# Moving the copies of the two smaller dilated caches from the prompt stick-breaking stage to the GpSimd queue of the tail stage

A Trainium2 kernel in raw Bass, reviewed for correctness before it was run.

## The reference

~~~python
import jax, jax.numpy as jnp
from jax import lax
import numpy as np
D_MODEL = 1024
BATCH = 1
SEQ = 1024
DEPTH = 1
DEC_BATCH = 8
DEC_SEQ = 8
PAST_LEN = 4096
PAGE_SIZE = 128
HEAD_DIM = 64
DILATED_GROUPS = ((128, 1), (512, 4), (2048, 16))
N_GROUPS = 3
H_A = 4
H_B = 4
D_A = N_GROUPS * H_A * HEAD_DIM
D_A_OUT = H_A * HEAD_DIM
D_B = H_B * HEAD_DIM
D_FF = 2816
CONV_W = 3
ROPE_THETA = 10000.0
EPS = 1e-6
Q_BLOCK = 128
SB_BIAS_INIT = -8.0
D_IN = 3 * D_A + 3 * D_B + 2 * D_MODEL
SPLITS = (D_A, 2 * D_A, 3 * D_A, 3 * D_A + D_B, 3 * D_A + 2 * D_B, 3 * D_A + 3 * D_B)
kernel_name = "hybrid_dilated_stickbreak_decoder_step"
def rmsnorm(x, g):
    xf = x.astype(jnp.float32)
    y = xf * lax.rsqrt(jnp.mean(xf * xf, axis=-1, keepdims=True) + EPS)
    return (y * g.astype(jnp.float32)).astype(x.dtype)
def rope(x, pos):
    half = HEAD_DIM // 2
    inv = ROPE_THETA ** (-jnp.arange(half, dtype=jnp.float32) / half)
    ang = pos.astype(jnp.float32)[:, None] * inv[None, :]
    cos = jnp.cos(ang)[:, None, :]
    sin = jnp.sin(ang)[:, None, :]
    xf = x.astype(jnp.float32)
    x1, x2 = xf[..., :half], xf[..., half:]
    return jnp.concatenate([x1 * cos - x2 * sin, x2 * cos + x1 * sin], axis=-1).astype(x.dtype)
def in_projection(x, pos, norm_g, w_in, b_gate):
    B, S, _ = x.shape
    h = rmsnorm(x, norm_g)
    z = h @ w_in
    qa, ka, va, qb, kb, vb, g = jnp.split(z, SPLITS, axis=-1)
    heads_a = (B, S, N_GROUPS * H_A, HEAD_DIM)
    qa = rope(qa.reshape(heads_a), pos).reshape(B, S, N_GROUPS, H_A, HEAD_DIM)
    ka = rope(ka.reshape(heads_a), pos).reshape(B, S, N_GROUPS, H_A, HEAD_DIM)
    va = va.reshape(B, S, N_GROUPS, H_A, HEAD_DIM)
    heads_b = (B, S, H_B, HEAD_DIM)
    qb, kb, vb = qb.reshape(heads_b), kb.reshape(heads_b), vb.reshape(heads_b)
    gate = jax.nn.sigmoid(g + b_gate).reshape(B, S, 2, D_MODEL)
    return qa, ka, va, qb, kb, vb, gate
def dilated_block(q, q_idx, k, v, window, dilation):
    n_keys = window // dilation + 1
    offs = jnp.arange(n_keys, dtype=jnp.int32) * dilation
    idx = q_idx[:, None] - offs[None, :]
    valid = idx >= 0
    idx_c = jnp.maximum(idx, 0)
    kg = k[:, idx_c]
    vg = v[:, idx_c]
    s = jnp.einsum('bqhd,bqjhd->bhqj', q, kg).astype(jnp.float32) * (HEAD_DIM ** -0.5)
    s = jnp.where(valid[None, None], s, -jnp.inf)
    lse = jax.nn.logsumexp(s, axis=-1)
    p = jnp.exp(s - lse[..., None])
    o = jnp.einsum('bhqj,bqjhd->bqhd', p.astype(v.dtype), vg)
    return o, lse.transpose(0, 2, 1)
def dilated_mixture(q, groups):
    outs, lses = [], []
    for g, (window, dilation) in enumerate(DILATED_GROUPS):
        k, v, q_idx = groups[g]
        o, lse = dilated_block(q[:, :, g], q_idx, k, v, window, dilation)
        outs.append(o)
        lses.append(lse)
    w = jax.nn.softmax(jnp.stack(lses, axis=0), axis=0)
    o = jnp.einsum('gbqh,gbqhd->bqhd', w.astype(outs[0].dtype), jnp.stack(outs, axis=0))
    B, Q = q.shape[:2]
    return o.reshape(B, Q, D_A_OUT)
def stick_breaking_block(q, q_pos, k, v, k_pos, sb_bias):
    z = jnp.einsum('bqhd,blhd->bhql', q, k).astype(jnp.float32) * (HEAD_DIM ** -0.5)
    z = z + sb_bias.astype(jnp.float32)[None, :, None, None]
    mask = (k_pos[None, :] < q_pos[:, None])[None, None]
    log_1m = jnp.where(mask, jax.nn.log_sigmoid(-z), 0.0)
    suffix = lax.cumsum(log_1m, axis=3, reverse=True) - log_1m
    a = jnp.where(mask, jnp.exp(jax.nn.log_sigmoid(z) + suffix), 0.0)
    o = jnp.einsum('bhql,blhd->bqhd', a.astype(v.dtype), v)
    B, Q = q.shape[:2]
    return o.reshape(B, Q, D_B)
def conv_ffn(h, conv_buf, w_up, conv_w, conv_b, w_down):
    u = h @ w_up
    u_ext = jnp.concatenate([conv_buf.astype(u.dtype), u], axis=1)
    S = u.shape[1]
    c = conv_b + conv_w[0] * u_ext[:, 0:S]
    for i in range(1, CONV_W):
        c = c + conv_w[i] * u_ext[:, i:i + S]
    a, b = jnp.split(c, 2, axis=-1)
    return (jax.nn.gelu(a) * b) @ w_down, u_ext[:, -(CONV_W - 1):]
def finish_block(x, o_a, o_b, gate, conv_buf, lw):
    (norm1_g, w_in, b_gate, w_proj_a, w_proj_b, w_o, norm2_g, w_up, conv_w, conv_b, w_down,
     sb_bias) = lw
    m = gate[:, :, 0] * (o_a @ w_proj_a) + gate[:, :, 1] * (o_b @ w_proj_b)
    x = x + m @ w_o
    f, new_conv = conv_ffn(rmsnorm(x, norm2_g), conv_buf, w_up, conv_w, conv_b, w_down)
    return x + f, new_conv
def prompt_layer(x, lw):
    B, S, _ = x.shape
    sb_bias = lw[11]
    pos = jnp.arange(S, dtype=jnp.int32)
    qa, ka, va, qb, kb, vb, gate = in_projection(x, pos, lw[0], lw[1], lw[2])
    nb = S // Q_BLOCK
    pos_blocks = pos.reshape(nb, Q_BLOCK)
    qa_blocks = qa.reshape(B, nb, Q_BLOCK, N_GROUPS, H_A, HEAD_DIM).transpose(1, 0, 2, 3, 4, 5)
    qb_blocks = qb.reshape(B, nb, Q_BLOCK, H_B, HEAD_DIM).transpose(1, 0, 2, 3, 4)
    def a_body(args):
        q_blk, q_idx = args
        return dilated_mixture(q_blk, [(ka[:, :, g], va[:, :, g], q_idx) for g in range(N_GROUPS)])
    def b_body(args):
        q_blk, q_pos = args
        return stick_breaking_block(q_blk, q_pos, kb, vb, pos, sb_bias)
    o_a = lax.map(a_body, (qa_blocks, pos_blocks)).transpose(1, 0, 2, 3).reshape(B, S, D_A_OUT)
    o_b = lax.map(b_body, (qb_blocks, pos_blocks)).transpose(1, 0, 2, 3).reshape(B, S, D_B)
    conv0 = jnp.zeros((B, CONV_W - 1, 2 * D_FF), x.dtype)
    y, new_conv = finish_block(x, o_a, o_b, gate, conv0, lw)
    kv_a = jnp.stack([ka, va], axis=3)
    new_kva = [kv_a[:, S - min(w, S):, g] for g, (w, _) in enumerate(DILATED_GROUPS)]
    new_kvb = jnp.stack([kb, vb], axis=2)
    return y, new_kva, new_kvb, new_conv
def sample_layer(x, kva_bufs, kvb_pool, page_table, conv_buf, lw):
    B, Sd, _ = x.shape
    sb_bias = lw[11]
    past_len = page_table.shape[1] * PAGE_SIZE
    pos = past_len + jnp.arange(Sd, dtype=jnp.int32)
    qa, ka, va, qb, kb, vb, gate = in_projection(x, pos, lw[0], lw[1], lw[2])
    groups, new_kva = [], []
    for g in range(N_GROUPS):
        buf = kva_bufs[g]
        lg = buf.shape[1]
        new_rows = jnp.stack([ka[:, :, g], va[:, :, g]], axis=2)
        full = jnp.concatenate([buf.astype(new_rows.dtype), new_rows], axis=1)
        groups.append((full[:, :, 0], full[:, :, 1], lg + jnp.arange(Sd, dtype=jnp.int32)))
        new_kva.append(full[:, -lg:])
    o_a = dilated_mixture(qa, groups)
    past = kvb_pool[page_table].reshape(B, past_len, 2, H_B, HEAD_DIM)
    new_kvb = jnp.stack([kb, vb], axis=2)
    full_b = jnp.concatenate([past.astype(new_kvb.dtype), new_kvb], axis=1)
    k_pos = jnp.arange(past_len + Sd, dtype=jnp.int32)
    o_b = stick_breaking_block(qb, pos, full_b[:, :, 0], full_b[:, :, 1], k_pos, sb_bias)
    y, new_conv = finish_block(x, o_a, o_b, gate, conv_buf, lw)
    return y, new_kva, new_kvb, new_conv
def setup_inputs(seed: int = 0) -> dict:
    key = jax.random.key(seed)
    ks = jax.random.split(key, 24)
    f32 = jnp.float32
    def nrm(k, shape, scale):
        return jax.random.normal(k, shape, f32) * scale
    n_pages = PAST_LEN // PAGE_SIZE
    n_used = DEC_BATCH * n_pages
    n_pool = n_used + max(1, n_used // 4)
    perm = jax.random.permutation(ks[0], n_pool)
    page_table = perm[:n_used].reshape(DEC_BATCH, n_pages).astype(jnp.int32)
    win = [min(w, PAST_LEN) for (w, _) in DILATED_GROUPS]
    return {
        "x_prompt": nrm(ks[1], (BATCH, SEQ, D_MODEL), 1.0),
        "x_sample": nrm(ks[2], (DEC_BATCH, DEC_SEQ, D_MODEL), 1.0),
        "cache_kva1": nrm(ks[3], (DEPTH, DEC_BATCH, win[0], 2, H_A, HEAD_DIM), 1.0),
        "cache_kva2": nrm(ks[4], (DEPTH, DEC_BATCH, win[1], 2, H_A, HEAD_DIM), 1.0),
        "cache_kva3": nrm(ks[5], (DEPTH, DEC_BATCH, win[2], 2, H_A, HEAD_DIM), 1.0),
        "cache_kvb": nrm(ks[6], (DEPTH, n_pool, PAGE_SIZE, 2, H_B, HEAD_DIM), 1.0),
        "cache_conv": nrm(ks[7], (DEPTH, DEC_BATCH, CONV_W - 1, 2 * D_FF), 1.0),
        "page_table": page_table,
        "norm1_g": 1.0 + nrm(ks[8], (DEPTH, D_MODEL), 0.02),
        "w_in": nrm(ks[9], (DEPTH, D_MODEL, D_IN), D_MODEL ** -0.5),
        "b_gate": nrm(ks[10], (DEPTH, 2 * D_MODEL), 0.02),
        "w_proj_a": nrm(ks[11], (DEPTH, D_A_OUT, D_MODEL), D_A_OUT ** -0.5),
        "w_proj_b": nrm(ks[12], (DEPTH, D_B, D_MODEL), D_B ** -0.5),
        "w_o": nrm(ks[13], (DEPTH, D_MODEL, D_MODEL), D_MODEL ** -0.5),
        "norm2_g": 1.0 + nrm(ks[14], (DEPTH, D_MODEL), 0.02),
        "w_up": nrm(ks[15], (DEPTH, D_MODEL, 2 * D_FF), D_MODEL ** -0.5),
        "conv_w": nrm(ks[16], (DEPTH, CONV_W, 2 * D_FF), CONV_W ** -0.5),
        "conv_b": nrm(ks[17], (DEPTH, 2 * D_FF), 0.02),
        "w_down": nrm(ks[18], (DEPTH, D_FF, D_MODEL), D_FF ** -0.5),
        "sb_bias": SB_BIAS_INIT + nrm(ks[20], (DEPTH, H_B), 0.1),
        "norm_f_g": 1.0 + nrm(ks[19], (D_MODEL,), 0.02),
    }
def reference(x_prompt, x_sample, cache_kva1, cache_kva2, cache_kva3, cache_kvb, cache_conv,
              page_table, norm1_g, w_in, b_gate, w_proj_a, w_proj_b, w_o, norm2_g, w_up,
              conv_w, conv_b, w_down, sb_bias, norm_f_g):
    xp, xs = x_prompt, x_sample
    p_kva1, p_kva2, p_kva3, p_kvb, p_conv = [], [], [], [], []
    s_kva1, s_kva2, s_kva3, s_kvb, s_conv = [], [], [], [], []
    for i in range(DEPTH):
        lw = (norm1_g[i], w_in[i], b_gate[i], w_proj_a[i], w_proj_b[i], w_o[i], norm2_g[i],
              w_up[i], conv_w[i], conv_b[i], w_down[i], sb_bias[i])
        xp, kva_p, kvb_p, conv_p = prompt_layer(xp, lw)
        xs, kva_s, kvb_s, conv_s = sample_layer(
            xs, [cache_kva1[i], cache_kva2[i], cache_kva3[i]], cache_kvb[i], page_table,
            cache_conv[i], lw)
        p_kva1.append(kva_p[0]); p_kva2.append(kva_p[1]); p_kva3.append(kva_p[2])
        p_kvb.append(kvb_p); p_conv.append(conv_p)
        s_kva1.append(kva_s[0]); s_kva2.append(kva_s[1]); s_kva3.append(kva_s[2])
        s_kvb.append(kvb_s); s_conv.append(conv_s)
    y_prompt = rmsnorm(xp, norm_f_g)
    y_sample = rmsnorm(xs, norm_f_g)
    return (y_prompt, y_sample,
            jnp.stack(p_kva1), jnp.stack(p_kva2), jnp.stack(p_kva3), jnp.stack(p_kvb), jnp.stack(p_conv),
            jnp.stack(s_kva1), jnp.stack(s_kva2), jnp.stack(s_kva3), jnp.stack(s_kvb), jnp.stack(s_conv))
_drawn_inputs = setup_inputs
def setup_inputs(seed=0):
    import zlib
    import numpy as np
    out = dict(_drawn_inputs(seed))
    spreads = {}
    factors = {'cache_kvb': 25.984,
     'norm1_g': 2.986,
     'b_gate': 8.0,
     'w_proj_b': 26.384,
     'norm2_g': 2.781,
     'conv_b': 3.682,
     'sb_bias': 64.0,
     'norm_f_g': 8.059}
    for name, (base, spread) in spreads.items():
        noise = np.random.default_rng([zlib.crc32(name.encode()), seed]).standard_normal(out[name].shape)
        drawn = base * np.exp(spread * noise) if base else spread * noise
        out[name] = __import__('jax').numpy.asarray(drawn.astype(out[name].dtype))
    for name, factor in factors.items():
        out[name] = (out[name] * factor).astype(out[name].dtype)
    return out
~~~

## The kernel before

This version passed the check below.

Parts that the change does not touch are left out, as marked.

~~~python
from contextlib import ExitStack, contextmanager
import concourse.bass as bass
import numpy as np
from concourse import mybir
F32 = mybir.dt.float32
F32R = mybir.dt.float32r
I32 = mybir.dt.int32
ALU = mybir.AluOpType
ACT = mybir.ActivationFunctionType
AX = mybir.AxisListType
ds = bass.ds
P = 128
D = 1024
KD = D // P
SEQ = 1024
QT = SEQ // P
NB = 8
NS = 8
SROWS = NB * NS
ROWS = SEQ + SROWS
RT = QT + 1
HD = 64
PAST = 4096
PAGE = 128
PAGES = PAST // PAGE
NPOOL = 320
FF = 2816
FT = FF // P
ZC = 3072
WCH = 512
QA, KA, VA, QB, KB, VB = 0, 768, 1536, 2304, 2560, 2816
EPS = 1e-6
SQRT = "sqrt_and_others"
SLOTS = 4
Z_MAX = 41.0
SCALE = HD ** -0.5
BIG = -1e30
EXP_LN = "natural_log_exp_and_others"
WINDOWS = (128, 512, 2048)
DILATIONS = (1, 4, 16)
CHUNK = 364
ROWCHUNKS = ((0, CHUNK), (CHUNK, 2 * CHUNK), (2 * CHUNK, ROWS))
FRONT = 2 * CHUNK
KH, SIDE = KD // 2, ROWS // 2
PLAIN_UP = 3
UNITS = FT - PLAIN_UP
FH = FT // 2
# ... lines 48 to 53 left out
def shape_constants():
    pos = np.concatenate([np.arange(SEQ), *[np.tile(PAST + np.arange(NS), NB)] * 2]).astype(np.float32)
# ... lines 56 to 94 left out
class Store:
    def __init__(self, nc, ctx, stage):
        self.nc, self.ctx, self.stage, self.sems = nc, ctx, stage, []
    def sb(self, name, shape, dt=F32):
        return self.ctx.enter_context(self.nc.sbuf_tensor(f"{self.stage}_{name}", shape, dt))
    def psum(self, name, cols):
        return self.ctx.enter_context(self.nc.psum_tensor(f"{self.stage}_{name}", [P, cols], F32))
    def sem(self, name):
        self.sems.append(self.nc.alloc_semaphore(f"{self.stage}_{name}"))
# ... lines 104 to 119 left out
SLOT_OF = {"S1": 0, "A22": 1, "S4": 2, "A11": 4, "A12": 5, "S2": 6, "S3": 7}
USER_OF = {"A11": "P1", "A12": "P2", "S4": "P3", "A22": "P4", "S1": "P5", "S2": "P6", "S3": "P7"}
SUM_OF = {"S3": 1, "S2": 2, "S1": 3, "S4": 4}
# ... lines 123 to 129 left out
def front_stage(nc, K, a, o, hT_hi, hT_lo, zs, gs, td, copied):
    with stage(nc, "fr") as s:
        w_in, b_gate = a["w_in"], a["b_gate"]
        XS, WS = 3, 3
        words = lambda *shape: [P, *shape]
        def shared(*sets):
            got, most = [], max(sum(int(np.prod(shape[1:])) for _, shape, _ in tiles) for tiles in sets)
            for tiles in sets:
                with ExitStack() as ctx:
                    for name, shape, dt in tiles:
                        got.append(ctx.enter_context(nc.sbuf_tensor(f"fr_{name}", shape, dt)))
# ... lines 141 to 186 left out
        NZ, NU = 6, D // P
        ROPED = (2, 3, 4)
        LASTZ = NZ - 1
# ... lines 190 to 192 left out
        HC = WCH // 2
# ... lines 194 to 215 left out
        def _(sp):
# ... lines 217 to 233 left out
            for p in range(NZ):
                for at, t in enumerate(orders[p]):
# ... lines 236 to 241 left out
                    if t < QT:
                        sp.dma_start(zs[t * P:t * P + P, column[p]:column[p] + WCH], zt[:, at % 3, :]).then_inc(z_stored[at % 3], 16)
                    for h in range(2 if t == QT else 0):
                        c0 = column[p] + h * HC
                        sp.dma_start(zs[SEQ:ROWS, c0:c0 + HC], zt[h * SROWS:(h + 1) * SROWS, at % 3, 0:HC]).then_inc(z_stored[at % 3], 16)
            for s_ in range(NU):
                if s_ == 2:
# ... lines 249 to 251 left out
                    for i, c in enumerate((QA, KA)):
                        sp.dma_start(K["lead"][:, i * D:(i + 1) * D].rearrange("p (t c) -> p t c", t=4),
                                     zs[0:4 * P, c:c + 256].rearrange("(t p) c -> p t c", p=P)).then_inc(K["lead_in"], 16)
                for i in range(2):
                    sp.wait_ge(g_done, 2 * s_ + i + 1)
                    g, row = 2 * s_ + (1 - i), us[s_ % 2][:, 1 - i, :]
                    sp.dma_start(gs[g][:, 0:SEQ], row[:, SROWS // 2:SROWS // 2 + SEQ]).then_inc(g_stored[s_ % 2], 16)
                    sp.dma_start(gs[g][:, SEQ:ROWS].rearrange("p (s r) -> p s r", s=2),
                                 row.rearrange("p (s r) -> p s r", r=SROWS // 2)[:, 0::ROWS // (SROWS // 2) - 1, :]).then_inc(g_stored[s_ % 2], 16)
            sp.wait_ge(g_stored[0], 64 * (NU // 2))
        @block.gpsimd
        def _(pool):
# ... lines 264 to 268 left out
            def copy_cache(b):
                pool.dma_start(o["s3"][b, 0:WINDOWS[2] - NS, :], a["cache3"][b, NS:WINDOWS[2], :]).then_inc(copied, 16)
            for i in range(4):
                pool.dma_start(raw0[:, 2 * i:2 * i + 2, :], w_view[:, 2 * i:2 * i + 2, column[0]:column[0] + WCH]).then_inc(first_in[i], 16)
# ... lines 273 to 752 left out
            p6(0)
            p5(0)
            p7(0)
            for s_ in range(NU):
                if s_ + 1 < NU:
                    p1(s_ + 1)
                p4(s_)
                p3(s_)
                if s_ + 1 < NU:
                    p2(s_ + 1)
                    p6(s_ + 1)
                    p5(s_ + 1)
                    p7(s_ + 1)
def transposed_product(pe, out, pairs):
    for i, (lhs, rhs) in enumerate(pairs):
        for n, (a, b) in enumerate(ROWCHUNKS):
            last = pe.matmul(out[:, n * 512:n * 512 + b - a], lhs, rhs[:, a:b], start=(i == 0), stop=(i == len(pairs) - 1))
    return last
def front(banks):
    return banks[:, 0:1024].rearrange("p (n r) -> p n r", r=512)[:, :, 0:CHUNK]
def back(banks, a=FRONT, b=ROWS):
    return banks[:, 1024 + a - FRONT:1024 + b - FRONT]
def pieces(row):
    return row.rearrange("p (n r) -> p n r", r=CHUNK)
def copy_caches(pool, a, o, copied, groups):
    for g in groups:
        w = WINDOWS[g]
        for b in range(NB):
            pool.dma_start(o[f"s{g + 1}"][b, 0:w - NS, :], a[f"cache{g + 1}"][b, NS:w, :]).then_inc(copied, 16)
def copy_new_rows(eng, o, zs, copied):
    n = 0
    for g, w in enumerate(WINDOWS):
        w = min(w, SEQ)
        for part, c0 in enumerate((KA + 256 * g, VA + 256 * g)):
            cols = slice(part * 256, part * 256 + 256)
            eng.dma_start(o[f"p{g + 1}"][:, cols], zs[SEQ - w:SEQ, c0:c0 + 256]).then_inc(copied, 16)
            eng.dma_start(o[f"s{g + 1}"][:, WINDOWS[g] - NS:WINDOWS[g], cols],
                          zs[SEQ:ROWS, c0:c0 + 256].rearrange("(b i) c -> b i c", i=NS)).then_inc(copied, 16)
            n += 2
    eng.dma_start(o["pb"], zs[0:SEQ, KB:ZC]).then_inc(copied, 16)
    eng.dma_start(o["sb"], zs[SEQ:ROWS, KB:ZC]).then_inc(copied, 16)
    return n + 2
def class_tiles(rows, g, part):
    if g == 0:
        return [((slice(0, P), slice(4 * part, 4 * part + 4)), rows[512 * part:512 * part + 512].rearrange("(t p) c -> p t c", p=P))]
    if g == 1:
        by_class = rows.rearrange("(h p r) c -> r p h c", p=P, r=4)
        return [((slice(0, P), slice(2 * r, 2 * r + 2)), by_class[r]) for r in (2 * part, 2 * part + 1)]
    by_class = rows.rearrange("(i t r) c -> r i t c", t=QT, r=2)
    return [((slice(64 * part, 64 * part + 64), slice(0, QT)), by_class[part])]
def prompt_dilated_stage(nc, K, a, zs, ls, oTd):
    with stage(nc, "pd") as s:
        qrow, krow = s.sb("qrow", [P, 2, QT, 256]), s.sb("krow", [P, 2, QT, 256])
# ... lines 806 to 808 left out
        UNITS = [(g, t) for g in range(3) for t in range(QT)]
        H, N = len(UNITS), 2 * len(UNITS)
# ... lines 811 to 827 left out
        LAG = H // 2
        LOADS = [(0, 0), (0, 1), (1, None), (2, None)]
# ... lines 830 to 834 left out
        def load_rows(eng, dst, c0, row_in):
            for i, (g, part) in enumerate(LOADS):
# ... lines 837 to 841 left out
                for p in range(2) if part is None else [part]:
                    for (ps, ts), src in class_tiles(rows, g, p):
                        eng.dma_start(dst[ps, g % 2, ts, :], src).then_inc(row_in[i], 16)
        def load_values(eng, groups, landed):
            for g in groups:
                for p in range(2):
# ... lines 848 to 850 left out
        def _(sp):
# ... lines 852 to 855 left out
            sp.dma_start(K["lead"][:, 0:2 * 768].rearrange("p (t c) -> p t c", t=2),
                         zs[0:2 * P, QB:ZC].rearrange("(t p) c -> p t c", p=P)).then_inc(K["lead_in"], 16)
            for hp in range(2):
                for g in range(3):
# ... lines 860 to 868 left out
            for hp in range(2):
                sp.wait_ge(o_done, 2 * hp + 2)
                sp.dma_start(oTd[:, hp, :], oT[:, hp, :]).then_inc(K["dilated_stored"], 16)
        @block.gpsimd
        def _(pool):
# ... lines 874 to 921 left out
        def _(dve):
            dve.wait_ge(mask_in, 16)
            def scores(n):
# ... lines 925 to 935 left out
                dve.wait_ge(s_done, 2 * n + 2)
                dve.tensor_scalar(nm[:, hp, g, t, :], mx[:, hp, g, t, :], -SCALE, None, ALU.mult).then_inc(nm_done, 1)
            def log_sums(hp, g):
                dve.wait_ge(lden_done, 3 * hp + g + 1)
# ... lines 940 to 962 left out
            def scale(n):
# ... lines 964 to 966 left out
                for h in range(2):
                    x = pr[:, hp, at[u] + h * wide:at[u] + h * wide + wide]
                    dve.tensor_scalar(x, x, share[:, hp, g, t, h:h + 1], None, ALU.mult).then_inc(scaled, 1)
            def read_out(hp):
                dve.wait_ge(v_done, (hp + 1) * H)
# ... lines 972 to 1071 left out
def prompt_stick_stage(nc, K, G, a, zs, oTd, extra_pool):
    with stage(nc, "ps") as s:
# ... lines 1074 to 1094 left out
        ORDER = (0, 1, 4, 6, 7, 5, 3, 2)
        TURN_NEW, SCORE_NEW, SUM_NEW = 2, 4, 6
        PAIRS = [(qt, hp) for qt in ORDER for hp in range(2)]
        new_tiles = [range(max(ORDER[:u], default=-1) + 1, qt + 1) for u, qt in enumerate(ORDER)]
        LONG = max(p for p, (qt, _) in enumerate(PAIRS) if qt >= QT // 2)
        N = len(PAIRS)
# ... lines 1101 to 1141 left out
        def _(sp):
            sp.dma_start(own_rows[:, 0, :], zs[2 * P:3 * P, QB:ZC]).then_inc(row_in[2], 16)
            sp.dma_start(G["kt"][0:SROWS].rearrange("p u x c -> p (u x c)")[:, 0:ZC], zs[SEQ:ROWS, :]).then_inc(G["rows_in"], 16)
            for t in range(3, QT):
                sp.dma_start(own_rows[:, t - 2, :], zs[t * P:t * P + P, QB:ZC]).then_inc(row_in[t], 16)
            sp.dma_start(G["table"][:, :], a["page_table"]).then_inc(G["table_in"], 16)
            sp.wait_ge(row_in[QT - 1], 16)
# ... lines 1149 to 1152 left out
            sp.dma_start(own01[:, :], a["own01"][0:SROWS, :]).then_inc(own_in, 16)
            sp.dma_start(G["new_v"][:, :], zs[SEQ:ROWS, VB:VB + 256]).then_inc(own_in, 16)
            load_pages(sp, G, a, (0, 1), 0, 2)
            sp.wait_ge(turned, t_at[LONG, turns[LONG] - 1] + 1)
            load_pages(sp, G, a, (0, 1), 2, 3)
            sp.wait_ge(o_done, N)
            sp.dma_start(oTd[:, 2:4, :], oT[:, :, :]).then_inc(G["o_stored"], 16)
        @block.gpsimd
        def _(pool):
# ... lines 1162 to 1169 left out
        def _(act):
# ... lines 1171 to 1180 left out
            def take_odds(n):
                L = length(n // 2)
                act.wait_ge(z_done, 2 * wave_after(n // 2) + n % 2 - 1)
                act.activation(odds[:, n % 8, 0:L], odds[:, n % 8, 0:L], ACT.Exp, scale=SCALE).then_inc(odds_done, 1)
            def soften(n):
                L = length(n // 2)
# ... lines 1187 to 1190 left out
            def leave(n):
                L = length(n // 2)
# ... lines 1193 to 1235 left out
        def _(dve):
            dve.tensor_scalar(bias_z[:, :], K["bias"][:, :], 1.0 / SCALE, None, ALU.mult).then_inc(bias_done, 1)
            dve.memset(qpad[:, :, :, :], 0.0).then_inc(zeroed, 1)
            dve.wait_ge(bias_done, 1)
# ... lines 1240 to 1251 left out
            def bias_new():
                z = wave_banks(wave_after(SCORE_NEW))
                dve.wait_ge(own_in, 80)
                dve.tensor_copy(bias_c[:, :].rearrange("p (h i) -> p h i", i=NS),
                                bias4[:, :].unsqueeze(2).to_broadcast([P, 4, NS])).then_inc(c_done, 1)
                dve.tensor_scalar(G["bias_z"][:, :], G["bias"][:, :], 1.0 / SCALE, None, ALU.mult).then_inc(c_done, 1)
                dve.wait_ge(c_done, 2)
                dve.wait_ge(z_ready, wave_after(SCORE_NEW) + 1)
# ... lines 1260 to 1292 left out
            def scan(n):
                L = length(n // 2)
# ... lines 1295 to 1298 left out
            def weigh(n):
                L = length(n // 2)
# ... lines 1301 to 1453 left out
def page_group(G, k, g, n=4):
# ... lines 1455 to 1463 left out
    return G["qk"][:, t:t + n, :, :].rearrange("p t j c -> p t (j c)")
def load_pages(eng, G, a, groups, first, last, consumed=None):
    for k in range(first, last):
        u = k % SLOTS
# ... lines 1468 to 1483 left out
def sample_stage(nc, K, G, a, zs, oTd, early):
    with stage(nc, "sm") as s:
        C = 4 * NS
        HALF = PAGES // 2
        STICK = 2 * NB
        STEPS = STICK + NB
# ... lines 1490 to 1524 left out
        def _(sp):
# ... lines 1526 to 1530 left out
            for g in range(3):
                sp.dma_start(vnew[C + g * NS:C + (g + 1) * NS, :, :],
                             zs[SEQ:ROWS, VA + g * 256:VA + g * 256 + 256].rearrange("(b i) c -> i b c", i=NS)).then_inc(vnew_in, 16)
            load_pages(sp, G, a, (0, 1), 4, STEPS, v_done)
            sp.wait_ge(v_done, STEPS - 2)
            sp.wait_ge(K["dilated_stored"], 32)
            sp.wait_ge(G["o_stored"], 16)
            for half, (w, part_in) in enumerate(((a["w_proj_a"], early["first_in"]), (a["w_proj_b"], early["rest_in"]))):
                for q in range(2 * half, 2 * half + 2):
                    sp.dma_start(early["wp_raw"][:, q, :], w[q % 2 * P:q % 2 * P + P, :]).then_inc(part_in, 16)
                for q in range(2 * half, 2 * half + 2):
                    sp.dma_start(early["oT"][:, q, 0:SEQ], oTd[:, q, :]).then_inc(part_in, 16)
            sp.wait_ge(early["first_in"], 64)
            sp.wait_ge(early["rest_in"], 64)
        @block.gpsimd
        def _(pool):
# ... lines 1547 to 1558 left out
        def _(act):
            act.preload_act_table_set(EXP_LN)
            for k in range(STEPS):
# ... lines 1562 to 1585 left out
                else:
# ... lines 1587 to 1598 left out
                    act.activation(factor[:, u:u + 1], peak[:, w:w + 1], ACT.Exp).then_inc(factor_done, 1)
            act.wait_ge(early["first_in"], 64)
            for q in range(2):
                act.activation(early["wp_hi"][:, q, :], early["wp_raw"][:, q, :], ACT.Copy).then_inc(wp_hi_done, 1)
            for q in range(2):
                act.activation(early["o_hi"][:, q, 0:SEQ], early["oT"][:, q, 0:SEQ], ACT.Copy).then_inc(o_hi_done, 1)
            act.preload_act_table_set(SQRT)
            act.wait_ge(early["rest_in"], 64)
            for q in range(2, 4):
                act.activation(early["wp_hi"][:, q, :], early["wp_raw"][:, q, :], ACT.Copy).then_inc(wp_hi_done, 1)
            act.wait_ge(x_done, 4 * (2 * NB - 1))
            act.activation(early["oT"][:, 2:4, SEQ:ROWS], oT[:, :, :], ACT.Copy).then_inc(split_done, 1)
            act.wait_ge(x_done, 4 * 2 * NB)
            act.activation(early["o_hi"][:, :, SEQ:ROWS], oT_a[:, :, :], ACT.Copy).then_inc(samples_hi_done, 1)
        @block.vector
        def _(dve):
# ... lines 1615 to 1641 left out
            def maxima(k):
# ... lines 1643 to 1652 left out
                dve.wait_ge(z_done, k + 1)
                dve.tensor_scalar(nm[:, w:w + 1], mx[:, w:w + 1], -SCALE, None, ALU.mult).then_inc(nm_done, 1)
            def tops(k):
                b = k // 3
# ... lines 1657 to 1742 left out
            def rest_o(q):
                dve.wait_ge(o_hi_done, q + 1)
                dve.tensor_tensor(early["o_lo"][:, q, 0:SEQ], early["oT"][:, q, 0:SEQ], early["o_hi"][:, q, 0:SEQ].bitcast(F32),
                                  ALU.subtract).then_inc(split_done, 1)
            dve.wait_ge(early["first_in"], 64)
            rest_wp(0)
            rest_wp(1)
# ... lines 1750 to 1759 left out
        def _(pe):
# ... lines 1761 to 1834 left out
            def values(k):
# ... lines 1836 to 1850 left out
                else:
                    b = k // 3
                    if b == 0:
                        pe.wait_ge(vnew_in, 48)
                    for j, at in enumerate((lambda g: g, lambda g: 4 + 2 * g, lambda g: 5 + 2 * g)):
                        for g in range(4):
                            add(g, awT[:, u, j, C * g:C * g + C], page(k, at(g))[:, 256:512], j == 0, False)
# ... lines 1858 to 1878 left out
                for hp in range(2):
                    pe.matmul(xbank[:, hp * C:hp * C + C], out[:, 2, hp * P:hp * P + P], fold[:, :], start=True, stop=True)
                pe.matmul(xbank[:, 2 * C:3 * C], share[:, b % 2:b % 2 + 1].to_broadcast([P, P]), fold[:, :],
                          start=True, stop=True).then_inc(x_ready, 1)
            scores(0)
            pe.wait_ge(small_in, 64)
            for k in range(STEPS):
                if k + 1 < STEPS:
                    turn(k + 1)
                if is_stick(k):
                    carry(k)
                else:
                    turn_maxima(k)
                turn_weights(k)
                if k + 1 < STEPS:
                    scores(k + 1)
                if k + 1 == STEPS:
                    spread_tops(k)
                values(k)
                if k >= 3 and is_stick(k):
                    (turn_out if k % 3 == 0 else turn_out_shared)(k // 3 - 1)
                if k + 1 == STEPS:
                    turn_out(NB - 1)
            turn_out_shared(NB - 1)
def tail_stage(nc, K, a, o, zs, gs, early, x2d, fd, sd, td):
    with stage(nc, "tl") as s:
        HC = D // 2
        YS = 4
        words = lambda *shape: [P, *shape]
        def shared(*sets):
            got, most = [], max(sum(int(np.prod(shape[1:])) for _, shape, _ in tiles) for tiles in sets)
            for tiles in sets:
                with ExitStack() as ctx:
                    for name, shape, dt in tiles:
                        got.append(ctx.enter_context(nc.sbuf_tensor(f"tl_{name}", shape, dt)))
            s.sb(f"room{len(s.sems)}_{sets[0][0][0]}", [P, most])
            return got
        oT, wp_raw, wp_hi, wp_lo, o_lo, o_hi01 = (early[n] for n in ("oT", "wp_raw", "wp_hi", "wp_lo", "o_lo", "o_hi"))
        _, _, _, _, o_hi23, x2, wo1_hi, wo1_lo, X_hi, X_lo, u1, c, _, t_tmp, _, kept, y, junk, gain_f = shared(
            (("room_oT", words(4, ROWS), F32), ("room_raw", words(4, D), F32), ("room_wp", words(4, D), F32),
             ("room_o", words(2, ROWS), F32), ("o_hi23", words(2, ROWS), F32R)),
            (("x2", words(RT, D), F32), ("wo1_hi", words(KD, HC), F32R), ("wo1_lo", words(KD, HC), F32R)),
            (("X_hi", words(3, KH, SIDE), F32R), ("X_lo", words(3, KH, SIDE), F32R), ("u1", words(2, ROWS), F32),
             ("c", words(2, ROWS), F32)),
            (("room_X", words(5, KH, SIDE), F32), ("t_tmp", words(KH, SIDE), F32)),
            (("room_x2", words(RT, D), F32), ("kept", words(4, 512), F32), ("y", words(YS, D), F32), ("junk", words(D), F32),
             ("gain_f", words(D), F32)))
        o_hi = [o_hi01[:, 0, :], o_hi01[:, 1, :], o_hi23[:, 0, :], o_hi23[:, 1, :]]
        gate, part, gain, xn, u0, t_one, _, raw1, fs_raw, fs0 = shared(
# ... lines 1928 to 1974 left out
        SECOND = (QT, *range(QT))
# ... lines 1976 to 1996 left out
        TILES = (0, 1, 2, 3, QT, 4, 5, 6, 7)
        FIRST = 5
        DOWN = ("P1", "P6", "P2", "P5", "P3", "P7", "P4")
        STEPS = len(DOWN) * FH
        LEAD = 5
        NORMS = ((0, 5), (5, 6), (6, 7), (7, 8), (8, 9))
        LAST = 2 * ((UNITS - 1) % 2)
        TURNS = (2 - LAST, 3 - LAST, 6, 7, 4, 5)
        S_BANKS = (LAST, LAST + 1)
        HALF1, HALF2 = slice(SROWS // 2, SIDE), slice(SIDE, SROWS // 2 + SEQ)
        QUARTERS = {"P1": ((0, 0),), "P6": ((0, 1), (1, 0), (1, 1)), "P2": ((0, 0),), "P5": ((0, 1), (1, 1)), "P3": ((0, 1),),
                    "P7": ((1, 0), (1, 1)), "P4": ((1, 0),)}
        ADDS = [(name, r, quarter) for name in DOWN for pairs in (
            [(r, q) for r in range(4) for q in QUARTERS[name]] if name != "P6" else [(r, q) for q in QUARTERS[name] for r in range(4)],)
            for r, quarter in pairs]
        ADDED = {what: n + 1 for n, what in enumerate(ADDS)}
# ... lines 2013 to 2054 left out
        def load_samples(eng, i):
            for s_ in range(2):
                c0 = s_ * (ROWS - SROWS // 2)
                eng.dma_start(fs_raw[:, :, s_ * SROWS // 2:(s_ + 1) * SROWS // 2],
                             fd[i * FH:(i + 1) * FH, :, c0:c0 + SROWS // 2].rearrange("k p r -> p k r")).then_inc(fs_in[i], 16)
        @block.sync
        def _(sp):
# ... lines 2062 to 2070 left out
            def load_step(n):
# ... lines 2072 to 2079 left out
                if sum_no is None:
                    sp.wait_ge(f_stored, 16 * (block * FH + k + 1))
                    sp.dma_start(to[:, 0:512], fd[block * FH + k][:, HALF2 if name == "P4" else HALF1]).then_inc(landed, 16)
                else:
                    sp.wait_ge(sums_stored, 16 * (k + 1 if name == "P7" else sums_made(FH + k)))
                    sp.dma_start(to[:, 0:512], sd[sum_no, k]).then_inc(landed, 16)
                if name in ("P1", "P2", "P3"):
                    r0, c0 = (0 if name == "P1" else FH) + k, 512 if name == "P3" else 0
                    sp.dma_start(to[:, 512:1024], a["w_down"][r0 * P:r0 * P + P, c0:c0 + 512]).then_inc(landed, 16)
                else:
                    sp.dma_start(to[:, 512:1024], td[k, :, ("P6", "P5", "P4", "P7").index(name), :]).then_inc(landed, 16)
            def store(i):
                t, rows = TILES[i], rows_of(TILES[i])
                sp.wait_ge(y_done, i + 1)
                sp.dma_start(o["y"][t * P:t * P + rows, :], y[0:rows, i % YS, :]).then_inc(y_out, 16)
            for i in range(2):
                sp.dma_start(gate[:, i, :], gs[8 * i]).then_inc(g_in[i], 16)
            sp.dma_start(cw[:, :, :].rearrange("p i t -> p (i t)"), a["conv_w"]).then_inc(small_in, 16)
            sp.dma_start(cb[:, :], a["conv_b"]).then_inc(small_in, 16)
            sp.dma_start(before[:, :, :], a["cache_conv"]).then_inc(small_in, 16)
            for ct in range(1, KD):
                for i in range(2):
                    sp.wait_ge(gated, 2 * (2 * ct - 1 + i))
                    sp.dma_start(gate[:, i, :], gs[8 * i + ct]).then_inc(g_in[i], 16)
                if ct < 7:
                    load_wo(ct - 1)
# ... lines 2106 to 2117 left out
            for j in range(1, PLAIN_UP):
                sp.wait_ge(up_lo_done, j)
                load_up(j, up_raw, up_in)
            sp.wait_ge(up_lo_done, PLAIN_UP)
            load_up(PLAIN_UP, up_raw, raw_in[0])
            sp.wait_ge(t_lo_done, 4)
            load_up(PLAIN_UP + 1, raw1, raw_in[1])
            for s_ in range(2, UNITS):
                sp.wait_ge(lo_made, 7 * (s_ - 1))
                load_up(PLAIN_UP + s_, up_raws[s_ % 2], raw_in[s_ % 2])
            for n in range(STEPS):
                if n == 4:
# ... lines 2130 to 2140 left out
        def _(pool):
            def store(j):
                pool.wait_ge(f_done, j + 1)
                pool.dma_start(fd[j], c[:, 1, :]).then_inc(f_stored, 16)
            def store_difference(j):
                pool.wait_ge(sum_step, sums_made(j))
                pool.dma_start(sd[2, j], s4[:, :]).then_inc(sums_stored, 16)
            def load_sums(j):
                k = j - FH
                pool.wait_ge(sums_stored, 16 * sums_made(j - 1))
                pool.wait_ge(f_stored, 16 * (k + 1))
                pool.dma_start(sums[:, 0, :], sd[2, k]).then_inc(sums_in, 16)
                pool.dma_start(sums[:, 1, :], fd[k][:, HALF2]).then_inc(sums_in, 16)
            def store_sums(j):
                n, k = sums_made(j - 1), j - FH
                pool.wait_ge(sum_step, n + 1)
                pool.dma_start(sd[1, k], sums[:, 0, :]).then_inc(sums_stored, 16)
                pool.wait_ge(sum_step, n + 2)
                pool.dma_start(sd[0, k], sums[:, 1, :]).then_inc(sums_stored, 16)
                pool.wait_ge(sum_step, n + 3)
                pool.dma_start(sd[3, k], s4[:, :]).then_inc(sums_stored, 16)
            for i, t in enumerate(SECOND):
                pool.wait_ge(x_added, RT + i + 1)
                pool.dma_start(x2d[t * P:t * P + rows_of(t), :], x2[0:rows_of(t), t, :]).then_inc(x2_stored, 16)
            pool.wait_ge(u_ready, 1)
            new_rows = copy_new_rows(pool, o, zs, rows_copied)
            for j in range(FH):
                store(j)
                store_difference(j)
            pool.wait_ge(u_ready, 2 * PLAIN_UP)
            for j in range(FH, FT):
                load_sums(j)
                store(j)
                store_sums(j)
            pool.wait_ge(beside, 4 * 2 * FT)
            pool.dma_start(o["conv"], last_rows[:, :, :]).then_inc(out_stored, 16)
            pool.wait_ge(p_ready, made("P3", UNITS - 1, UNITS))
            for i, t in enumerate(TILES):
                pool.wait_ge(step_lo, 5 + 2 * i)
                pool.dma_start(x2[0:rows_of(t), t, :], x2d[t * P:t * P + rows_of(t), :]).then_inc(x2_back[i // FIRST], 16)
                if i == 2:
                    pool.wait_ge(fs_lo_done, 1)
                    pool.wait_ge(f_stored, 16 * FT)
                    load_samples(pool, 1)
            pool.wait_ge(step_lo, 4 * FH)
            pool.wait_ge(sum_step, sums_made(FT - 1))
            pool.wait_ge(f_done, FT)
            pool.dma_start(gain_f[:, :], a["norm_f_g"].partition_broadcast(P)).then_inc(gain_f_in, 16)
            for i in range(FIRST):
                t, rows = TILES[i], rows_of(TILES[i])
                pool.wait_ge(y_done, i + 1)
                pool.dma_start(o["y"][t * P:t * P + rows, :], y[0:rows, i % YS, :]).then_inc(y_stored[i % YS], 16)
            pool.wait_ge(rows_copied, 16 * new_rows)
        @block.scalar
        def _(act):
# ... lines 2196 to 2228 left out
            def last_tap(j, i):
# ... lines 2230 to 2232 left out
                elif i == 0:
                    act.wait_ge(c11_done, j - PLAIN_UP + 1)
                    act.wait_ge(c12_done, j - PLAIN_UP + 1)
                else:
                    act.wait_ge(c21_done, j - PLAIN_UP + 1)
                    act.wait_ge(c22_done, j - PLAIN_UP + 1)
                if j:
                    act.wait_ge(f_done, j)
# ... lines 2241 to 2252 left out
            def head_sum(i):
# ... lines 2254 to 2259 left out
                if i == 3:
                    act.wait_ge(u_ready, 2 * PLAIN_UP)
                act.activation((T2_hi, T3_hi, T4_hi, T1_hi)[i], (t_two, t_tmp[:, :, :], t_two, t_one[:, :, :])[i],
                               ACT.Copy).then_inc(t_hi_done, 1)
            def head(s_, name):
# ... lines 2265 to 2267 left out
                if s_ == 0:
                    act.wait_ge(u_ready, 2 * PLAIN_UP if SLOT_OF[name] < 4 else 2 * PLAIN_UP - 2)
                else:
                    act.wait_ge(p_ready, made(USER_OF[name], s_ - 1, UNITS))
                act.activation(slots[:, SLOT_OF[name], 0, :, :], weights(s_, name), ACT.Copy).then_inc(hi_made, 1)
            def keep_p1(s_):
                act.wait_ge(p_ready, made("P1", s_, UNITS))
                if s_ >= 2:
                    act.wait_ge(tap, 8 * (PLAIN_UP + s_ - 1))
                    act.wait_ge(beside, 8 * (PLAIN_UP + s_ - 1))
                elif s_ == 1:
                    act.wait_ge(tap, 8 * PLAIN_UP)
                    act.wait_ge(beside, 8 * PLAIN_UP)
                else:
                    act.wait_ge(t_lo_done, 3)
# ... lines 2283 to 2762 left out
        def _(pe):
# ... lines 2764 to 2827 left out
            def p1(s_):
                if s_ == 0:
                    pe.wait_ge(evicted, 4 * PLAIN_UP)
                if s_ >= 2:
                    pe.wait_ge(c21_done, s_ - 1)
# ... lines 2833 to 2965 left out
def program(nc, a, o, scratch):
    zs, gs, oTd = scratch["zs"], scratch["gs"], scratch["oTd"]
    with ExitStack() as ctx:
        s = Store(nc, ctx, "all")
        K = {}
        names = ("ident", "later", "ones", "strict")
        for name in names:
            K[name] = s.sb(name, [P, a[name].shape[1]])
        copied = s.sem("copied")
        K["bias"] = s.sb("bias", [P, 4])
        K["ident_in"], K["others_in"], K["lead_in"] = s.sem("ident_in"), s.sem("others_in"), s.sem("lead_in")
        K["lead"] = s.sb("lead", [P, 2 * D])
        with ExitStack() as c1:
            E = Store(nc, c1, "early")
            early = {"oT": E.sb("oT", [P, 4, ROWS]), "wp_raw": E.sb("wp_raw", [P, 4, D]),
                     "wp_hi": E.sb("wp_hi", [P, 4, D], F32R), "o_hi": E.sb("o_hi", [P, 2, ROWS], F32R)}
        with ExitStack() as c1:
            E = Store(nc, c1, "split")
            early["o_lo"], early["wp_lo"] = E.sb("o_lo", [P, 4, ROWS], F32R), E.sb("wp_lo", [P, 4, D], F32R)
        early["first_in"], early["rest_in"] = s.sem("early_first_in"), s.sem("early_rest_in")
        K["g_stored"], K["dilated_stored"] = [s.sem(f"g_stored{i}") for i in range(2)], s.sem("dilated_stored")
        with ExitStack() as c1:
            K["held"] = Store(nc, c1, "held").sb("rows", [P, 2, ROWS])
            with ExitStack() as c2:
                s1 = Store(nc, c2, "h1")
                hT_hi, hT_lo = s1.sb("hi", [P, KD, ROWS], F32R), s1.sb("lo", [P, KD, ROWS], F32R)
                front_stage(nc, K, a, o, hT_hi, hT_lo, zs, gs, scratch["td"], copied)
            prompt_dilated_stage(nc, K, a, zs, scratch["ls"], oTd)
            s1 = Store(nc, c1, "pg")
            G = {"pages": s1.sb("pages", [P, PAGES, 512]), "odds": s1.sb("odds", [P, 8, SEQ]), "soft": s1.sb("soft", [P, 4, SEQ]),
                 "qk": s1.sb("qk", [P, QT, 4, P]), "oT": K["held"][:, :, 0:SEQ], "o_stored": s1.sem("o_stored"),
                 "bias": s1.sb("bias", [P, 1]), "bias_z": s1.sb("bias_z", [P, 1]), "total": s1.sb("total", [P, NB]),
                 "qpad": s1.sb("qpad", [P, 8, NB, 4 * NS]), "new_kT": s1.sb("new_kT", [P, 8, SROWS]),
                 "new_sp": s1.sb("new_sp", [SROWS, NB, 4 * NS]), "new_aw": s1.sb("new_aw", [SROWS, NB, 4 * NS]),
                 "new_v": s1.sb("new_v", [SROWS, 256]),
                 "table": s1.sb("table", [1, NB * PAGES], I32), "table_in": s1.sem("table_in"),
                 "kt": s1.sb("kt", [P, 2, 4, 512]), "rows_in": s1.sem("rows_in"),
                 "page_in": [[s1.sem(f"page_in{u}{g}") for g in range(4)] for u in range(SLOTS)]}
            prompt_stick_stage(nc, K, G, a, zs, oTd, lambda pool: copy_caches(pool, a, o, copied, (0, 1)))
            sample_stage(nc, K, G, a, zs, oTd, early)
        tail_stage(nc, K, a, o, zs, gs, early, scratch["x2d"], scratch["fd"], scratch["sd"], scratch["td"])
        with nc.Block() as block:
            @block.sync
            def _(sp):
                sp.wait_ge(copied, 16 * len(WINDOWS) * NB)
def kernel(**inputs):
    import concourse.bacc as bacc
    from concourse.bass_utils import run_bass_kernel_spmd as run
    def arr(name):
        return np.asarray(inputs[name])
    c = np.ascontiguousarray
    feeds = {
        "x": c(np.concatenate([arr("x_prompt").reshape(SEQ, D), arr("x_sample").reshape(SROWS, D)])),
        "norm1_g": arr("norm1_g").reshape(D), "w_in": arr("w_in").reshape(D, -1),
        "b_gate": c(arr("b_gate").reshape(2 * D // P, P).T),
        "w_proj_a": arr("w_proj_a").reshape(256, D), "w_proj_b": arr("w_proj_b").reshape(256, D),
        "w_o": arr("w_o").reshape(D, D), "norm2_g": arr("norm2_g").reshape(D), "w_up": arr("w_up").reshape(D, 2 * FF),
        "conv_w": c(arr("conv_w").reshape(3, 2 * FT, P).transpose(2, 0, 1).reshape(P, 6 * FT)),
        "conv_b": c(arr("conv_b").reshape(2 * FT, P).T),
        "w_down": arr("w_down").reshape(FF, D), "sb_bias": arr("sb_bias").reshape(4),
        "stick_bias": c(np.tile(np.repeat(arr("sb_bias").reshape(4), NS), 4).reshape(P, 1)), "norm_f_g": arr("norm_f_g"),
        "page_table": arr("page_table").reshape(1, NB * PAGES),
        "cache1": arr("cache_kva1").reshape(NB, 128, 512), "cache2": arr("cache_kva2").reshape(NB, 512, 512),
        "cache3": arr("cache_kva3").reshape(NB, 2048, 512), "pool": arr("cache_kvb").reshape(NPOOL, PAGE, 512),
        "cache_conv": c(arr("cache_conv").reshape(NB * 2, 2 * FT, P).transpose(2, 1, 0)),
# ... lines 3031 to 3039 left out
    for name, v in feeds.items():
        arrays["in_" + name] = v
        a[name] = nc.dram_tensor("in_" + name, v.shape, mybir.dt.from_np(v.dtype), kind="ExternalInput").ap()
    for name, shape in outs.items():
        o[name] = nc.dram_tensor("out_" + name, shape, F32, kind="ExternalOutput").ap()
    scratch = {"zs": nc.dram_tensor("zs", (ROWS, ZC), F32, kind="Internal").ap(),
               "gs": nc.dram_tensor("gs", (2 * D // P, P, ROWS), F32, kind="Internal").ap(),
               "ls": nc.dram_tensor("ls", (2, SEQ, 6), F32, kind="Internal").ap(),
               "x2d": nc.dram_tensor("x2d", (ROWS, D), F32, kind="Internal").ap(),
               "td": nc.dram_tensor("td", (FH, P, 4, 512), F32, kind="Internal").ap(),
               "sd": nc.dram_tensor("sd", (4, FH, P, 512), F32, kind="Internal").ap(),
               "fd": nc.dram_tensor("fd", (FT, P, ROWS), F32, kind="Internal").ap(),
               "oTd": nc.dram_tensor("oTd", (P, 4, SEQ), F32, kind="Internal").ap()}
    program(nc, a, o, scratch)
    got = run(nc, [arrays], core_ids=[0]).results[0]
    g = {name: got["out_" + name] for name in outs}
# ... lines 3056 to 3065 left out
~~~

## The change

The old rows of `cache1` and `cache2` must be carried into `s1` and `s2`, a DRAM-to-DRAM copy that no later step needs. This version no longer issues all sixteen copies during the prompt stick-breaking stage. It issues them in the tail stage, two per trip, from the GpSimd loop that stores the feed-forward rows and sums. The shared semaphore `copied` is passed into the tail, and the final block still waits for all the cache copies.

~~~diff
--- before.py
+++ after.py
@@ -773,13 +773,12 @@
 def back(banks, a=FRONT, b=ROWS):
     return banks[:, 1024 + a - FRONT:1024 + b - FRONT]
 def pieces(row):
     return row.rearrange("p (n r) -> p n r", r=CHUNK)
-def copy_caches(pool, a, o, copied, groups):
-    for g in groups:
+def copy_caches(pool, a, o, copied, b):
+    for g in range(2):
         w = WINDOWS[g]
-        for b in range(NB):
-            pool.dma_start(o[f"s{g + 1}"][b, 0:w - NS, :], a[f"cache{g + 1}"][b, NS:w, :]).then_inc(copied, 16)
+        pool.dma_start(o[f"s{g + 1}"][b, 0:w - NS, :], a[f"cache{g + 1}"][b, NS:w, :]).then_inc(copied, 16)
 def copy_new_rows(eng, o, zs, copied):
     n = 0
     for g, w in enumerate(WINDOWS):
         w = min(w, SEQ)
@@ -1899,9 +1898,9 @@
                     (turn_out if k % 3 == 0 else turn_out_shared)(k // 3 - 1)
                 if k + 1 == STEPS:
                     turn_out(NB - 1)
             turn_out_shared(NB - 1)
-def tail_stage(nc, K, a, o, zs, gs, early, x2d, fd, sd, td):
+def tail_stage(nc, K, a, o, zs, gs, early, x2d, fd, sd, td, copied):
     with stage(nc, "tl") as s:
         HC = D // 2
         YS = 4
         words = lambda *shape: [P, *shape]
@@ -2166,8 +2165,10 @@
             new_rows = copy_new_rows(pool, o, zs, rows_copied)
             for j in range(FH):
                 store(j)
                 store_difference(j)
+                if PLAIN_UP <= j < PLAIN_UP + NB:
+                    copy_caches(pool, a, o, copied, j - PLAIN_UP)
             pool.wait_ge(u_ready, 2 * PLAIN_UP)
             for j in range(FH, FT):
                 load_sums(j)
                 store(j)
@@ -3000,11 +3001,11 @@
                  "new_v": s1.sb("new_v", [SROWS, 256]),
                  "table": s1.sb("table", [1, NB * PAGES], I32), "table_in": s1.sem("table_in"),
                  "kt": s1.sb("kt", [P, 2, 4, 512]), "rows_in": s1.sem("rows_in"),
                  "page_in": [[s1.sem(f"page_in{u}{g}") for g in range(4)] for u in range(SLOTS)]}
-            prompt_stick_stage(nc, K, G, a, zs, oTd, lambda pool: copy_caches(pool, a, o, copied, (0, 1)))
+            prompt_stick_stage(nc, K, G, a, zs, oTd, lambda pool: None)
             sample_stage(nc, K, G, a, zs, oTd, early)
-        tail_stage(nc, K, a, o, zs, gs, early, scratch["x2d"], scratch["fd"], scratch["sd"], scratch["td"])
+        tail_stage(nc, K, a, o, zs, gs, early, scratch["x2d"], scratch["fd"], scratch["sd"], scratch["td"], copied)
         with nc.Block() as block:
             @block.sync
             def _(sp):
                 sp.wait_ge(copied, 16 * len(WINDOWS) * NB)
~~~

## The check

The check is the build for the chip, then a run in the instruction-level simulator with its race detector on. The run must end, and the outputs must be finite and agree with the reference within bounds. The ways it can end:

A. it passes
B. a data race: two accesses to the same memory (SBUF, PSUM or DRAM) that nothing orders, a PSUM bank conflict among them
C. a semaphore race: a wait that different increments can meet, or an increment or clear that is not ordered with a wait and can change what the wait sees
D. deadlock or hang: instructions wait on each other for ever, whether the build finds the cycle, the simulator stops, or the run times out
E. NaN or inf turns up in an output or on the way
F. wrong values: finite, but they differ from the reference by more than the check allows
G. a read of memory that was never written or still holds another tile's data, or an access out of bounds
H. the build refuses the kernel: no space, an operand or instruction that the hardware rules do not allow, or a check of the builder such as low-precision accumulation
I. the chip stops the program with an error

## The review, before the run

**Count on `copied`.** This is the first place a hang could come from.
- The final block waits for `16 * len(WINDOWS) * NB`, which is 16 * 3 * 8 = 384.
- The front stage's `copy_cache(b)` handles `cache3`, one copy per batch, and that code is untouched.
- The tail must supply the other 16 copies. `FT` is 22 and `FH` is 11, so `for j in range(FH)` runs j = 0..10.
- The guard `PLAIN_UP <= j < PLAIN_UP + NB` is 3 <= j < 11, which selects j = 3..10. That is eight trips with b = 0..7.
- Each trip issues g = 0 and g = 1, giving 16 DMAs and 256 counts. With the front's 128 the sum is exactly 384.
- The loop is just long enough: one trip fewer would lose b = 7 and hang the last wait.

**Lifetime of `copied`.** It belongs to the outer `Store(nc, ctx, "all")`, not to the "tl" stage. A stage that clears its own semaphores on exit should therefore leave it alone. The final `sp.wait_ge` covers the copies.

**Semaphore race.** The only visible wait on `copied` is for the full total, so no subset of increments can satisfy it early. All its increments come from the GpSimd queue, as before.

**Destinations.**
- `copy_caches` writes `o["s1"][b, 0:120, :]` and `o["s2"][b, 0:504, :]`.
- `copy_new_rows` writes rows `WINDOWS[g] - NS:WINDOWS[g]`, which are 120..127 and 504..511. The bytes are disjoint.
- The two sets can now be in flight close together. They are not ordered by a wait on `copied`, and both were already on the GpSimd queue.
- The untouched `s3` pair has the same form and passed.

**Sources.** `cache1` and `cache2` are external inputs that nothing writes. No SBUF or PSUM tile is involved, so no slot is reused.

**Deadlock in the GpSimd queue.** `copy_caches` contains no wait. It sits after `store(j)` and `store_difference(j)`, whose waits on `f_done` and `sum_step` are unchanged. The copies can delay the transfers behind them, so `f_stored` and `sums_stored` may rise later, but no dependency is added. Consumers wait on counts, not on time.

**Counts on `f_stored` and `sums_stored`.** The copies increment neither, so `16 * (k + 1)`, `16 * FT` and `16 * sums_made(...)` keep their meaning. The relative order of those stores on the queue is unchanged. The Trainium skill's DMA page says that sharing a queue does not order completions; any reliance on that here predates the change.

**Stick stage.** `lambda pool: None` still accepts the one argument. The old callable also returned `None`. The stick and sample stages receive no `copied`, so nothing visible in them waits for these copies.

**Names and arguments.** The signature ends in `copied`, and the call passes it last, after `scratch["td"]`. `a`, `o`, `NB` and `PLAIN_UP` are reachable in the GpSimd function. The tail's own row counter is `rows_copied`, so there is no visible shadowing. The only visible call of `copy_caches` uses the new form.

**Bounds and descriptors.** b stays in 0..7. Slice shapes match on both sides at 120 x 512 and 504 x 512, unchanged from the old code. Two copies per trip load the queue less densely than sixteen in a row.

**Numerics.** No arithmetic changes.

**Least trusted place.** The overlap of these copies with `copy_new_rows` on `s1` and `s2` deserves the least trust, followed by the exact fit of eight batches into j = 3..10. Byte ranges close the first and the count closes the second.

Chances: A 94%, B 2%, C 1%, D 1.5%, E 0.2%, F 0.4%, G 0.3%, H 0.5%, I 0.1%.

Forecast: A

## The result

The version passed the check. It also gave the right result on a Trainium2 chip.

## Which parts matter

Each of these was run through the same check:

- the change without its part at lines 2170 to 2170 (from `pool.wait_ge(u_ready, 2 * PLAIN_UP)`) of the kernel before: deadlocked ("DeadlockException: Deadlock detected! / simulate(): machine quiescent with 5 timeline(s) still parked — deadlock: /   core 0 I-24977: parked on SemWait { wait: SyncWait { sync_type: semaphore, id: 100, ant_name: Some("all_copied"), wait_mode: sem_ge_imm, wait_value: Some(384), wait_reg: None }, receive_overhead_ns: 0 }")

## Why

**The count on `copied`.** This is the place that an omission breaks, and a run shows it.
- The waiter is `sp.wait_ge(copied, 16 * len(WINDOWS) * NB)`, which is 16 * 3 * 8 = 384. It stands in the last block of `program`, after the call of `tail_stage` in code order.
- The increments it needs stand earlier in code order: `copy_cache(b)` in the front stage for `cache3`, and now `copy_caches` in the tail's GpSimd block for `cache1` and `cache2`.
- `FT` is 2816 / 128 = 22 and `FH` is 11, so the loop runs j = 0..10. The guard `if PLAIN_UP <= j < PLAIN_UP + NB:` admits j = 3..10, which gives b = 0..7.
- Each trip issues two DMAs, so the tail adds 8 * 2 * 16 = 256. The front must supply 128, one copy for each of eight batches. Its call sites are left out, but the pass shows that it supplies at least that much.

The run without the guarded call in the loop deadlocked. The message shows a `SemWait` on `all_copied` with `wait_value: Some(384)`. No cycle of waits is needed to explain it. The stick stage's callable already did nothing, so the 256 counts had no source left and the final wait could never be met. The message counts five parked timelines and prints one, so where the other four stood is not shown.

A smaller slip would lie in the range itself. The eight trips end exactly at the last j. A guard that started one trip later with b shifted alike would drop b = 7 and lose 32 counts. With exactly 128 from the front, the wait would stop at 352. This was not run.

**Lifetime of the semaphore.** `copied = s.sem("copied")` is made in the outer `Store(nc, ctx, "all")`, and the tool's name `all_copied` confirms it. It is not one of the tail stage's own semaphores, and the final wait collects the copies.

**Waiting only for the total.** Many DMAs share this semaphore. The Trainium skill's page "DMA: Bandwidth & Descriptors" says that an intermediate value of a shared semaphore does not tell which transfer has landed. The only visible wait takes 384, which is the full total if the front adds exactly 128; no mixture of partial increments can then satisfy it early.

**Destinations beside `copy_new_rows`.** Both write `s1` and `s2` from the GpSimd queue, and no wait on `copied` orders them. They need none, because the rows are disjoint. The old rows go to `[b, 0:w - NS, :]`, rows 0..119 and 0..503. The new rows go to `WINDOWS[g] - NS:WINDOWS[g]`, rows 120..127 and 504..511. An upper bound of `w` in the copy's destination, with a source of the same length, would have made the two overlap; not run.

**The queue.** `copy_caches` contains no wait and touches neither `f_stored` nor `sums_stored`. Thresholds such as `16 * (k + 1)` and `sums_made(...)` keep their meaning, and the copies add no dependency to the tail.

The evidence does not settle whether the move saves time, nor the exact count that the front stage adds.

## On a chip

This version also gave the right result on a Trainium2 chip, so that point is not left open for the run made. The simulator pass alone would not settle the completion order and timing of the moved DMAs beside the tail's own stores: the skill's DMA page says that one queue does not order completions, and the code relies here on disjoint rows and a wait for the full total. No time measured on the chip is shown.

## The review in hindsight

The forecast was right. The deciding step was the count on `copied`: the review turned `FH` into 11, the guard into j = 3..10, and the two calls per trip into 256, then set the sum against 384. The run with the guarded call left out confirms that this was the place to count, since it stopped on that very wait. The review also foresaw the form of such a failure when it wrote that "one trip fewer would lose b = 7 and hang the last wait".

The place it trusted least, the overlap with `copy_new_rows`, was closed by the row ranges, and the clean pass with the race detector agrees.

One step is firmer than the printed code allows. The review takes the front stage as "one copy per batch" and calls the sum "exactly 384", while the calls of `copy_cache` are left out. What can be inferred is at least 128, because the wait was met, and less than 384, because the run with the part left out hung.

## What to carry to other kernels

When work that increments a shared semaphore moves from one stage to another, add up the increments at the new place over the real loop range, together with those that stay elsewhere, and compare the sum with the final wait; removing the old issue without a complete new one leaves a wait for the full total unmet for ever. Check that the semaphore belongs to a scope that outlives both stages. When several DMAs in flight at once share one semaphore, let the wait ask for their full total, since an intermediate value does not say which transfer has landed.
